# A change to a kernel

A Trainium2 kernel in raw Bass. Each change is traced through the code before it is run; then its result is given, and at the end why.

## The inputs

From the reference program:

~~~python
D_MODEL = 1024
BATCH = 1
SEQ = 512
DEPTH = 1
CHUNK = 64
PLE_DIM = 256
POOL_WIDTH = D_MODEL // 4
POOL_GROUPS = 4
POOL_GROUP_DIM = POOL_WIDTH // POOL_GROUPS
POOL_WINDOWS = (2, 4, 8, 16)
ATTN_HEAD_DIM = 64
ATTN_HEADS = (3 * D_MODEL // 8) // ATTN_HEAD_DIM
ATTN_WIDTH = ATTN_HEADS * ATTN_HEAD_DIM
N_PREV_CHUNKS = 8
BAND_CHUNKS = N_PREV_CHUNKS + 1
REL_CLIP = 128
SSM_WIDTH = D_MODEL - POOL_WIDTH - ATTN_WIDTH
SSM_GROUP_DIM = 16
SSM_GROUPS = SSM_WIDTH // SSM_GROUP_DIM
SSM_STATE = 64
MIX_WIDTH = POOL_WIDTH + ATTN_WIDTH + SSM_WIDTH
IN_PROJ_WIDTH = POOL_WIDTH + 3 * ATTN_WIDTH + SSM_WIDTH
N_EXPERTS = 16
N_EXPERT_GROUPS = 4
EXPERTS_PER_GROUP = N_EXPERTS // N_EXPERT_GROUPS
TOP_K = 2
D_EXPERT = D_MODEL // 4
DN_ALPHA = (2 * DEPTH) ** 0.25
DN_BETA = (8 * DEPTH) ** -0.25
NORM_EPS = 1e-5
kernel_name = 'hybrid_pool_chunkattn_s5_grouped_moe'
~~~

The reference program's inputs, by name, type and shape:

~~~text
x: float32 [1, 512, 1024]
p: float32 [1, 1, 512, 256]
w_in: float32 [1, 1024, 1792]
w_out: float32 [1, 1024, 1024]
w_pool: float32 [1, 4, 64, 64]
pool_scale: float32 [1, 256]
rel_bias: float32 [1, 6, 257]
ssm_a_re: float32 [1, 24, 64]
ssm_a_im: float32 [1, 24, 64]
ssm_log_dt: float32 [1, 24]
ssm_b_re: float32 [1, 24, 64, 16]
ssm_b_im: float32 [1, 24, 64, 16]
ssm_c_re: float32 [1, 24, 16, 64]
ssm_c_im: float32 [1, 24, 16, 64]
ssm_d: float32 [1, 384]
w_glu: float32 [1, 384, 384]
b_glu: float32 [1, 384]
g_pool: float32 [1, 256]
g_attn: float32 [1, 384]
g_ssm: float32 [1, 384]
ln1_g: float32 [1, 1024]
ln1_b: float32 [1, 1024]
ln2_g: float32 [1, 1024]
ln2_b: float32 [1, 1024]
w_router: float32 [1024, 16]
router_bias: float32 [16]
w_exp_gate: float32 [1, 16, 1024, 256]
w_exp_up: float32 [1, 16, 1024, 256]
w_exp_down: float32 [1, 16, 256, 1024]
w_ple_gate: float32 [1, 1024, 1024]
w_ple_proj: float32 [1, 256, 1024]
~~~

## The kernel

This version passes the check below. Parts that the changes do not touch are left out, as marked.

~~~python
from contextlib import ExitStack
import numpy as np
import concourse.bass as bass
from concourse import mybir
F32 = mybir.dt.float32
F32R = mybir.dt.float32r
I32 = mybir.dt.int32
ALU = mybir.AluOpType
ACT = mybir.ActivationFunctionType
AX = mybir.AxisListType
P = 128
D = 1024
T = 512
NT = T // P
KD = D // P
POOL_W, ATT_W, SSM_W = 256, 384, 384
IN_W = POOL_W + 3 * ATT_W + SSM_W
HEADS, HD = 6, 64
# ... lines 19 to 41 left out
NG = Q + G
C_ARE, C_AIM, C_LDT = 0, NG, 2 * NG
C_BRE = 3 * NG
C_BIM = C_BRE + NG * GD
C_CA = C_BIM + NG * GD
C_CB = C_CA + G * GD
SSM_COLS = C_CB + G * GD
V_D, V_BG, V_GAIN, V_PS, V_RB, V_RC = 0, 3, 6, 14, 16, 32
VEC_COLS = 38
FIRST_K = (0, 1, 2, 4, 6, KD)
QK_ORDER = (("q", 0), ("q", 1), ("q", 2), ("k", 0), ("k", 1), ("k", 2))
QK_BANKS = (3, 4, 5, 6, 1, 2)
POOL_BANKS = (7, 0)
# ... lines 55 to 61 stand in the diff
GLU_BANKS = (1, 2, 4)
PROB_AT = {0: 0, 2: 128, 3: 512, 1: 1024}
SCORE_AT = ({0: (1, 0), 2: (1, 128), 3: (2, 0), 1: (3, 0)},
            {0: (4, 0), 2: (4, 128), 3: (5, 0), 1: (3, 256)})
WO_SPLIT = (5, 6, 7, 0, 1)
MIX_AT = ((0, 1), (5, 6, 7), (2, 3, 4))
WO_AT = ((2, 1, 6), (7, 0, 3))
PG_AT, PP_AT = (2, 7), (1, 0)
PG_FIRST, PG_ORDER = (0, 1, 2), (5, 6, 7, 4, 3)
B_ROUTER, B_COUNT = 6, 3
B_TOK, B_GU, B_ACT, B_DN = (4, 5), (3, 6), (7, 0), (1, 2)
OH_BANKS = ((3, 6), (7, 0), (1, 2), (4, 5))
PT_AT = {0: 0, 1: 512, 3: 896, 2: 1024}
PT_BANKS = (0, 6, 3)
PT_UNITS = [((0,), 0, 512), ((1, 3), 512, 512), ((2,), 1024, 256)]
def trunk(nc, io, out):
    with ExitStack() as ctx:
# ... lines 79 to 83 left out
        RA = sb("region_a", [P, 14336])
# ... lines 85 to 87 left out
        RF = sb("region_f", [P, 4096])
        RG = sb("region_g", [P, 4096])
# ... lines 90 to 98 left out
        ln_mv = sb("ln_mv", [P, NT, 2])
        ln_rs = sb("ln_rs", [P, NT, 2])
        att_mx = sb("att_mx", [P, HEADS, NT])
        att_sm = sb("att_sm", [P, HEADS, NT])
# ... lines 103 to 105 left out
        w_ssm = RA[:, O_SSM:O_SSM + KD * 384].rearrange("p (k n) -> p k n", k=KD)
        w_q = RA[:, O_Q:O_Q + KD * 384].rearrange("p (k n) -> p k n", k=KD)
        w_k = RA[:, O_K:O_K + KD * 384].rearrange("p (k n) -> p k n", k=KD)
        w_v = RA[:, O_V:O_V + KD * 384].rearrange("p (k n) -> p k n", k=KD)
        w_up = RA[:, O_PL:O_PL + KD * 256].rearrange("p (k n) -> p k n", k=KD)
        prob = RA[:, 0:7680].rearrange("p (r n) -> p r n", r=HEADS)
        w_glu = RA[:, 12288:13440].rearrange("p (k n) -> p k n", k=3)
# ... lines 113 to 135 left out
        rbias = RF[:, 0:1536].rearrange("p (h n) -> p h n", h=HEADS)
        rot = RF[:, 1536:3096].rearrange("p (r q c) -> p r q c", r=2, q=Q)
        decay = RF[:, 3096:3864]
        xh = RF[:, :].rearrange("p (t d) -> p t d", t=NT)
# ... lines 140 to 142 left out
        probT = [home.rearrange("p (r n) -> p r n", r=2) for home in (RG[:, 0:2560], RA[:, 0:2560], RA[:, 2560:5120])]
# ... lines 144 to 164 left out
        sq2 = RA[:, 9216:10240].rearrange("p (r n) -> p r n", r=2)
        ebuf = [RA[:, 0:6144], RB[:, 0:6144], RA[:, 6144:12288], RC[:, 0:6144]]
# ... lines 167 to 173 left out
        pg_hi = over("ple_gate_upper", KD * D, A0 + 4 * 6144)
        pg_lo = over("ple_gate_lower", KD * D, C0)
        H_AT = (A0 + 4 * 4096, R0, R0 + 4 * 2048, B0 + 4 * 6144)
        h_hi = [over(f"hidden_upper{t}", D, H_AT[t]) for t in range(NT)]
        h_lo = [over(f"hidden_lower{t}", D, H_AT[t] + 4 * D) for t in range(NT)]
        gu_lo = [over(f"gate_up_lower{b}", 2 * KD * DE, E0[b]) for b in range(4)]
        wg_hi = over("glu_upper", 3 * SSM_W, A0 + 4 * 7680)
        wg_lo = over("glu_lower", 3 * SSM_W, A0 + 4 * 12288)
# ... lines 182 to 184 left out
        dn_lo = [over(f"down_lower{b}", 2 * D, E0[b] + 4 * 4096) for b in range(4)]
# ... lines 186 to 190 left out
        wo_hi = {k: over(f"out_upper{k}", D, at) for k, at in
                 ((0, A0), (1, A0 + 4 * D), (5, A0 + 4 * 2 * D), (6, A0 + 4 * 3 * D), (7, H0 + 4 * 6144))}
        wo_lo = {k: over(f"out_lower{k}", D, B0 + 4 * D * k) for k in WO_SPLIT}
# ... lines 194 to 204 left out
        bank = [ctx.enter_context(nc.psum_tensor(f"bank{i}", [P, 512], F32)) for i in range(8)]
# ... lines 206 to 209 left out
        h_d = dram("h_scratch", (T, D))
        inv_d = dram("slot_scratch", (SLOT_TILES * P, 2), I32)
        zero_d = dram("zero_scratch", (P, D))
        ye_d = dram("expert_scratch", (2 * T, D))
# ... lines 214 to 231 left out
        y_one = RA[:, 6144:8192].rearrange("p (t d) -> p t d", t=2)
        t_iota = RH[:, 7168:7168 + T]
        onehot = [over(f"onehot{i}", T, C0 + 4 * (8192 + i * T)) for i in range(LATE)]
        yl_hi = [over(f"late_upper{i}", D, B0 + 4 * (2 * i * D)) for i in range(LATE)]
        yl_lo = [over(f"late_lower{i}", D, B0 + 4 * ((2 * i + 1) * D)) for i in range(LATE)]
# ... lines 237 to 239 left out
        io_o = sb("io_o", [P, OVER])
        wgt = sb("wgt", [P, 2, NT])
        S = {n: sem(n) for n in (
            "xw_hi_set xw_lo_set x_in4 wq_in wo_hi_set wo_lo_set pe_mix wpg0_in x_in0 x_in1 x_in2 x_in3 wqk_in wv_in wup_in small_in par_in rb_in gp_in wglu_in rc_in "
            "wo_in wpg_in wpp_in ln_in xh_in "
            "const_set dve_step act_step gp_step uT_done qk_done pool_in_done v_done rates_in bx_ready bxT_done "
            "kern_in kern_done rot_ready xrot_done "
            "u_out u_back m0_in s_ready s_moved y_evac y_out y_back yin_ready gelu_done glu_lo_set glu_sig ssm_done "
            "pool_ready pool_mixed pe_u pe_qk pe_pool pe_v pe_bxT pe_kern pe_x pe_s pe_pt pe_pv pe_pm pe_y "
            "pe_glu s_read s_max p_exp p_norm pt_evac pv_evac sq_done sq_added pe_sq rms_sqrt x_scaled wo_read pe_wo "
            "ang trig rt_by_token sel_ready gu_hi_set gu_lo_set z_ready ln_sqrt h_ready pe_hT hT_evac h_out0 h_out1 h_out2 h_out3 pe_rt sig_rt pe_cnt slots_ready inv_put "
            "inv_back tok_ready ye_zero ple_hi_set ple_lo_set pe_pg pe_pp ple_sig ple_done "
# ... lines 252 to 258 stand in the diff
        eu_v = io["w_exp_up"].rearrange("e (p k) n -> e p (k n)", k=KD)
        ed_v = io["w_exp_down"].rearrange("e (p k) n -> e p (k n)", k=2)
        @block.sync
        def _(sp):
            def load(dst, src, signal):
                sp.dma_start(dst, src).then_inc(S[signal], 16)
            xv = io["xT"].rearrange("(p k) t -> p k t", k=KD)
            for i in range(5):
                ks = slice(FIRST_K[i], FIRST_K[i + 1])
                load(xT[:, ks, :], xv[:, ks, :], f"x_in{i}")
                load(w_ssm[:, ks, :], w_in_v[:, ks, POOL_W + 3 * ATT_W:IN_W], f"x_in{i}")
            load(w_q, w_in_v[:, :, POOL_W:POOL_W + ATT_W], "wq_in")
            load(par[:, C_BRE:SSM_COLS], io["ssm_par"][:, C_BRE:SSM_COLS], "par_in")
# ... lines 272 to 274 left out
            load(w_v, w_in_v[:, :, POOL_W + 2 * ATT_W:POOL_W + 3 * ATT_W], "wv_in")
            sp.wait_ge(S["rot_ready"], 2)
            sp.dma_start(zero_d, RH[:, 3072:3072 + D]).then_inc(S["ye_zero"], 16)
# ... lines 278 to 291 left out
            load(w_glu, io["w_glu"].rearrange("(k p) n -> p k n", p=P), "wglu_in")
# ... lines 293 to 301 left out
            sp.wait_ge(S["s_read"], HEADS)
            load(xh, io["x"].rearrange("(t p) d -> p t d", p=P), "xh_in")
# ... lines 304 to 322 left out
            for t in range(NT):
                sp.wait_ge(S["h_ready"], t + 1)
                sp.dma_start(h_d[t * P:(t + 1) * P, :], xh[:, t, :]).then_inc(S[f"h_out{t}"], 16)
# ... lines 326 to 354 left out
            sp.wait_ge(S["y_in0"], 32)
# ... lines 356 to 370 left out
            for t in range(NT - 1):
                sp.wait_ge(S["o_dve"], t + 1)
                sp.dma_start(out[t * P:(t + 1) * P, :], xh[:, t, :]).then_inc(S["out_st"], 16)
            for half in range(2):
                cols = slice(half * 512, half * 512 + 512)
                sp.wait_ge(S["o_dve"], NT + half)
                sp.dma_start(out[(NT - 1) * P:NT * P, cols], xh[:, NT - 1, cols]).then_inc(S["out_st"], 16)
            sp.wait_ge(S["out_st"], 16 * (NT + 1))
        @block.gpsimd
        def _(gp):
            n = [0]
            def link(ins):
                n[0] += 1
                ins.then_inc(S["gp_step"], 1)
                gp.wait_ge(S["gp_step"], n[0])
# ... lines 386 to 413 left out
            while m < NC:
# ... lines 415 to 428 left out
                link(g.tensor_tensor(orr, orr, t, ALU.subtract))
# ... lines 430 to 443 left out
            gp.wait_ge(S["pool_in_done"], 2)
# ... lines 445 to 459 left out
            g.tensor_tensor(a, a, plT, ALU.subtract).then_inc(S["pool_ready"], 1)
# ... lines 461 to 464 left out
            def scale_x(t):
                g.tensor_scalar(xh[:, t, :], xh[:, t, :], ALPHA, None, ALU.mult).then_inc(S["x_scaled"], 1)
# ... lines 467 to 485 left out
            def gather(dst, idx, signal):
                gp.indirect_dma_start(out=dst, out_offset=None, in_=h_d,
                                      in_offset=bass.IndirectOffsetOnAxis(ap=idx, axis=0),
                                      bounds_check=T - 1, oob_is_err=False).then_inc(S[signal], 16)
            def scatter(idx, src, signal):
                gp.indirect_dma_start(out=ye_d, out_offset=bass.IndirectOffsetOnAxis(ap=idx, axis=0),
                                      in_=src, in_offset=None,
                                      bounds_check=2 * T - 1, oob_is_err=False).then_inc(S[signal], 16)
# ... lines 494 to 512 left out
            gp.wait_ge(S["y_in0"], 32)
            for t in range(2, NT):
                gp.dma_start(xh[:, t, :], yv[t, 0], accum_op=ALU.add).then_inc(S[f"y_in{t}"], 16)
            with gp.If(n_over > 0):
# ... lines 517 to 519 left out
                gp.wait_ge(S["one_added"], 1)
                for c in range(2 * NT):
                    gp.dma_start(ye_d[c * P:(c + 1) * P, :], zero_d).then_inc(S["o_acc"], 16)
                gp.wait_ge(S["o_acc"], 16 * 2 * NT)
# ... lines 524 to 533 left out
                for k in range(2):
                    for t in range(NT):
                        gp.dma_start(xh[:, t, :], yv[t, k], accum_op=ALU.add).then_inc(S["o_acc"], 16)
                    gp.wait_ge(S["o_acc"], 16 * NT * (3 + k))
        @block.scalar
        def _(ac):
            a = nc.scalar
            n = [0]
            def link(ins):
                n[0] += 1
                ins.then_inc(S["act_step"], 1)
                ac.wait_ge(S["act_step"], n[0])
# ... lines 546 to 556 left out
            for i in range(3):
                ac.wait_ge(S[f"x_in{2 + i}"], 32)
                k = slice(2 + 2 * i, 4 + 2 * i)
                a.activation(ux_hi[:, 2 * i * T:2 * (i + 1) * T].rearrange("p (k t) -> p k t", k=2), xT[:, k, :], ACT.Copy).then_inc(S["xw_hi_set"], 1)
                a.activation(uw_hi[:, 2 * i * SSM_W:2 * (i + 1) * SSM_W].rearrange("p (k n) -> p k n", k=2), w_ssm[:, k, :],
                             ACT.Copy).then_inc(S["xw_hi_set"], 1)
            ac.wait_ge(S["wq_in"], 16)
            a.activation(qw_hi[:].rearrange("p (k n) -> p k n", k=6), w_q[:, 2:KD, :], ACT.Copy).then_inc(S["xw_hi_set"], 1)
            ac.wait_ge(S["small_in"], 32)
            for m in range(2):
                link(a.activation(ps_gain[:, m:m + 1], vec[:, V_PS + m:V_PS + m + 1], ACT.Copy, scale=gain(m)))
            ac.wait_ge(S["par_in"], 16)
            link(a.activation(par[64:P, C_CA:C_CB], par[64:P, C_CA:C_CB], ACT.Copy, scale=-1.0))
            link(a.activation(par[:, C_CB:SSM_COLS], par[:, C_CB:SSM_COLS], ACT.Copy, scale=-1.0))
            a.activation(cp[:, :, 0, :], par[:, C_CA:C_CB].rearrange("p (g h) -> p g h", g=G), ACT.Copy).then_inc(S["kern_in"], 1)
            for m in range(3):
                ac.wait_ge(S["pe_u"], m + 1)
                a.activation(uT[:, m, :].rearrange("p (j c) -> p j c", j=CH),
                             bank[m][:].rearrange("p (c j) -> p j c", j=CH), ACT.Copy).then_inc(S["uT_done"], 1)
# ... lines 576 to 578 left out
            def qk_copy(n):
                name, m = QK_ORDER[n]
                ac.wait_ge(S["pe_qk"], n + 1)
                a.activation((qT if name == "q" else kT)[:, m, :], bank[QK_BANKS[n]][:], ACT.Copy).then_inc(S["qk_done"], 1)
            def pool_copy(m):
                ac.wait_ge(S["pe_pool"], m + 1)
                a.activation(plT[:, m, :], bank[POOL_BANKS[m]][:], ACT.Copy).then_inc(S["pool_in_done"], 1)
            ac.wait_ge(S["wqk_in"], 16)
            a.activation(kw_hi[:].rearrange("p (k n) -> p k n", k=6), w_k[:, 2:KD, 0:P], ACT.Copy).then_inc(S["xw_hi_set"], 1)
# ... lines 588 to 594 left out
            a.activation(b_st[0:64], bb[0:64, 0, Q:NG, :], ACT.Copy).then_inc(S["kern_in"], 1)
            a.activation(b_st[64:P], bb[64:P, 1, Q:NG, :], ACT.Copy).then_inc(S["kern_in"], 1)
            qk_copy(3)
            for k in range(6):
                ac.wait_ge(S["pe_bxT"], k + 1)
                r, q = k // 3, 4 * (k % 3)
                a.activation(bxT[:, r, q:q + 4, :], bank[BXT_BANKS[k]][:].rearrange("p (q s) -> p q s", q=4),
                             ACT.Copy).then_inc(S["bxT_done"], 1)
            def exps(h):
                ac.wait_ge(S["s_max"], h + 1)
                for i in range(NT):
                    o, w = PROB_AT[i], (i + 1) * P
                    blk = prob[:, h, o:o + w]
                    last = a.activation(blk, blk, ACT.Exp, bias=att_mx[:, h, i:i + 1],
                                        accum_out=att_sm[:, h, i:i + 1])
                    if i < NT - 1:
                        link(last)
                last.then_inc(S["p_exp"], 1)
            pool_copy(0)
            for m, w in ((0, 4), (1, 2)):
                ac.wait_ge(S["pe_kern"], m + 1)
                a.activation(kern[:, 4 * m:4 * m + w], bank[KERN_BANKS[m]][:, 0:w * P].rearrange("p (n l h) -> p n l h", n=w, l=CH),
                             ACT.Copy).then_inc(S["kern_done"], 1)
            exps(0)
            exps(1)
# ... lines 620 to 625 stand in the diff
            def pt_copy(h):
                for u, (_, o, w) in enumerate(PT_UNITS):
                    k = 3 * h + u
                    ac.wait_ge(S["pe_pt"], k + 1)
                    a.activation(probT[h // 2][:, h % 2, o:o + w], bank[PT_BANKS[k % 3]][:, 0:w], ACT.Copy).then_inc(S["pt_evac"], 1)
            def pv_copy(pair, dst):
                ac.wait_ge(S["pe_pv"], pair + 1)
                a.activation(hdT[:, 2 + pair, :], bank[PV_BANKS[pair]][:], ACT.Copy, scale=gain(2 + pair)).then_inc(S["pv_evac"], 1)
                a.activation(dst, bank[PV_BANKS[pair]][:], ACT.Square).then_inc(S["sq_done"], 1)
            def gate(m):
                ac.wait_ge(S["pe_glu"], m + 1)
                a.activation(sgl[:, m, :], bank[GLU_BANKS[m]][:], ACT.Sigmoid, bias=vec[:, V_BG + m:V_BG + m + 1]).then_inc(S["glu_sig"], 1)
            def ssm_square(m, dst):
                ac.wait_ge(S["ssm_done"], 2 * m + 1)
                a.activation(dst, sgl[:, m, :], ACT.Square).then_inc(S["sq_done"], 1)
            def y_copy(m):
# ... lines 642 to 671 stand in the diff
            gate(0)
            gate(1)
            ac.wait_ge(S["pool_ready"], 1)
            ssm_square(0, ssum[1])
            gate(2)
            ssm_square(1, sq2[:, 0, :])
            for m in range(2):
                ac.wait_ge(S["pe_pm"], m + 1)
                a.activation(hdT[:, m, :], bank[PM_BANKS[m]][:], ACT.Copy, scale=ps_gain[:, m:m + 1]).then_inc(S["pool_mixed"], 1)
            ssm_square(2, sq2[:, 1, :])
            a.activation(ssum[0], bank[PM_BANKS[0]][:], ACT.Square, scale=vec[:, V_PS:V_PS + 1]).then_inc(S["sq_done"], 1)
            ac.wait_ge(S["sq_added"], 1)
            a.activation(sq2[:, 0, :], bank[PM_BANKS[1]][:], ACT.Square, scale=vec[:, V_PS + 1:V_PS + 2]).then_inc(S["sq_done"], 1)
# ... lines 685 to 691 left out
            for k in WO_SPLIT:
                a.activation(hd_hi[k][:], hdT[:, k, P:T], ACT.Copy).then_inc(S["wo_hi_set"], 1)
            ac.wait_ge(S["wo_in"], 16)
            for k in (0, 1, 5, 6, 7):
                a.activation(wo_hi[k][:], w_o[:, k, :], ACT.Copy).then_inc(S["wo_hi_set"], 1)
            def gate_upper(k):
                a.activation(pg_hi[:, k * D:(k + 1) * D], w_pg[:, k, :], ACT.Copy).then_inc(S["ple_hi_set"], 1)
# ... lines 699 to 702 left out
            for g in range(3):
                a.activation(rms_r[:, g, :], bank[4][:, g * NT:(g + 1) * NT], ACT.Sqrt, bias=eps_t[:],
# ... lines 705 to 707 left out
            def hT_copy(t):
                for u in range(2):
                    ac.wait_ge(S["pe_hT"], 2 * t + u + 1)
                    a.activation(hT[:, 4 * u:4 * u + 4, t * P:(t + 1) * P], bank[4 + u][:].rearrange("p (k t) -> p k t", k=4),
                                 ACT.Copy).then_inc(S["hT_evac"], 1)
            def hidden_upper(t):
                ac.wait_ge(S["hT_evac"], 2 * t + 2)
                a.activation(h_hi[t][:].rearrange("p (k t) -> p k t", k=KD), hT[:, :, t * P:(t + 1) * P], ACT.Copy).then_inc(S["ple_hi_set"], 1)
# ... lines 716 to 722 left out
            for t in range(NT):
                ac.wait_ge(S["z_ready"], t + 1)
                a.activation(ln_rs[:, t, 0:1], ln_mv[:, t, 1:2], ACT.Sqrt, bias=eps_t[:]).then_inc(S["ln_sqrt"], 1)
# ... lines 726 to 736 left out
            a.activation(rtT, bank[B_ROUTER][:], ACT.Copy).then_inc(S["sig_rt"], 1)
# ... lines 738 to 741 left out
            def hgT_copy(e, r):
                ac.wait_ge(S["pe_hgT"], e + 1)
                a.activation(hgT[:, r, 0:2, :], bank[B_TOK[0]][:, 0:2 * P].rearrange("p (k s) -> p k s", k=2), ACT.Copy)
                a.activation(x_hi[r][:, 0:2 * P], bank[B_TOK[0]][:, 2 * P:4 * P], ACT.Copy).then_inc(S["hgT_evac"], 1)
                a.activation(x_hi[r][:, 2 * P:6 * P], bank[B_TOK[1]][:], ACT.Copy).then_inc(S["hgT_evac"], 1)
            def gate_up_upper(b, loads):
                ac.wait_ge(S[f"e_in{b}"], 48 * loads)
                for c in range(KS // 2):
                    at = (KD - KS + 2 * c) * DE
                    a.activation(gu_hi[:].rearrange("p (u n) -> p u n", u=2)[:, :, 2 * c * DE:2 * (c + 1) * DE],
                                 ebuf[b][:, 0:4096].rearrange("p (u n) -> p u n", u=2)[:, :, at:at + 2 * DE], ACT.Copy).then_inc(S["gu_hi_set"], 1)
            def expert(e, b, loads, last=False):
                r = b % 2
                if last:
                    ac.wait_ge(S[f"e_in{b}"], 48 * loads)
                    ac.wait_ge(S["pe_dn"], NE - 3)
                    a.activation(dn_hi_last[:], ebuf[b][:, 4096:6144], ACT.Copy).then_inc(S["dn_hi_set"], 1)
# ... lines 759 to 764 left out
                a.activation(act_hi[r][:], bank[B_ACT[r]][:, 0:DE], ACT.Copy).then_inc(S["aT_hi"], 1)
# ... lines 766 to 768 left out
                a.activation(dn_hi[:], ebuf[b][:, 4096:6144], ACT.Copy).then_inc(S["dn_hi_set"], 1)
            def y_copy(e, halves):
# ... lines 771 to 774 left out
                for half in halves:
                    a.activation(y_e[b][:, half * 512:half * 512 + 512], bank[B_DN[half]][:], ACT.Copy,
                                 scale=inv_w[:, e, 1:2]).then_inc(S["ye_evac"], 1)
            def late_upper(i, half, banks):
                a.activation(yl_hi[i][:, half * 512:half * 512 + 512], bank[banks[half]][:], ACT.Copy,
# ... lines 780 to 793 left out
                ac.wait_ge(S["pe_dn"], NE + half)
                late_upper(1, half, B_TOK)
            n_over = ac.value_load(over_i[0:1, 0:1], min_val=0, max_val=OVER)
            with ac.If(n_over > 0):
                with ac.Fori(0, OVER) as o:
                    with ac.If(o < n_over):
                        ac.wait_ge(S["o_pe"], 4 * o + 1)
                        for u in range(2):
                            a.activation(hgT[:, 0, 4 * u:4 * u + 4, :], bank[B_TOK[u]][:].rearrange("p (k s) -> p k s", k=4),
                                         ACT.Copy).then_inc(S["o_act"], 1)
                        ac.wait_ge(S["o_pe"], 4 * o + 2)
                        a.activation(act_e[:, 0, 0, :], bank[B_GU[0]][:, 0:DE], ACT.Silu).then_inc(S["o_act"], 1)
                        ac.wait_ge(S["o_pe"], 4 * o + 3)
# ... lines 807 to 815 stand in the diff
                deviation(t)
        @block.tensor
        def _(pe):
            mm = nc.tensor.matmul
            def project(bank_i, w, m, signal):
                for k in range(KD):
                    last = mm(bank[bank_i][:], w[:, k, m * P:(m + 1) * P], xT[:, k, :], start=(k == 0), stop=(k == KD - 1))
                last.then_inc(S[signal], 1)
            pe.wait_ge(S["gp_step"], 2)
            for _ in range(7):
                mm(bank[7][:, 0:P], ones[:], ones[:], start=True, stop=True)
            for k in range(2):
                pe.wait_ge(S[f"x_in{k}"], 32)
# ... lines 829 to 847 left out
            def qk_split(n, w, w_hi, w_lo, width, parts):
                _, m = QK_ORDER[n]
# ... lines 850 to 860 left out
            def v_tile(t, bank_i):
                for k in range(KD):
                    last = mm(bank[bank_i][:, 0:ATT_W], xT[:, k, t * P:(t + 1) * P], w_v[:, k, :], start=(k == 0), stop=(k == KD - 1))
                last.then_inc(S["pe_v"], 1)
# ... lines 865 to 884 left out
            def products(pair):
                for r in range(2):
                    for q in range(Q):
                        if q % 6 == 0:
                            for signal, count in pair[2 * r + q // 6]:
                                pe.wait_ge(S[signal], count)
                        for h in range(2):
                            last = mm(bank[X_BANKS[r][q // 6]][64 * h:64 * h + 64, (q % 6) * NC:(q % 6 + 1) * NC], bxT[:, r, q, 64 * h:64 * h + 64],
                                      uch[:, 2 * q + h, :], start=True, stop=True)
                last.then_inc(S["pe_x"], 1)
            def turn_probs(h):
                pe.wait_ge(S["p_norm"], h + 1)
# ... lines 897 to 903 stand in the diff
                    c = 0
                    for j in tiles:
                        for i in range(j, NT):
                            o = PROB_AT[i] + j * P
                            last = nc.tensor.transpose(bank[PT_BANKS[k % 3]][:, c:c + P], prob[:, h, o:o + P], ident[:])
                            c += P
                    last.then_inc(S["pe_pt"], 1)
            def weigh_values(pair):
                for j in range(NT):
                    o = PT_AT[j]
                    for odd in range(2):
                        h = 2 * pair + odd
                        last = mm(bank[PV_BANKS[pair]][64 * odd:64 * odd + 64, j * P:T], vN[:, j, h * HD:(h + 1) * HD],
                                  probT[pair][:, odd, o:o + T - j * P], start=(j == 0), stop=(j == NT - 1))
# ... lines 918 to 928 left out
            for n, (signal, count) in enumerate([("uT_done", 3), ("uT_done", 3), ("qk_done", 4), ("bxT_done", 1), ("bxT_done", 2), ("bxT_done", 3)]):
                pe.wait_ge(S[signal], count)
# ... lines 931 to 935 left out
            pe.wait_ge(S["s_read"], 2)
            for n in range(G // 4):
                for i in range(4):
                    g, at = 4 * n + i, 32 * i
                    last = mm(bank[KERN_BANKS[n // 4]][at:at + GD, (n % 4) * P:(n % 4 + 1) * P], b_st[:, g, :],
                              cp[:, g, 0:CH, :].rearrange("p l h -> p (l h)"), start=True, stop=True, tile_position=(0, at))
                if n in (3, 5):
                    last.then_inc(S["pe_kern"], 1)
            pe.wait_ge(S["u_back"], 16)
            products([[("s_read", 2)], [("pool_in_done", 1)], [("bxT_done", 5)], [("bxT_done", 6)]])
            pe.wait_ge(S["kern_done"], 1)
            qk(4)
            pe.wait_ge(S["kern_done"], 2)
            qk(5)
            pe.wait_ge(S["xrot_done"], 1)
# ... lines 951 to 960 stand in the diff
                    dst = bank[Y_BANKS[m]][:, i * NC:(i + 1) * NC]
                    mm(dst, m0[:, g].rearrange("p l h -> p (l h)"), uch[:, g, :], start=True, stop=False)
                    last = mm(dst, cp[:, g, 1:CH + 1, :].rearrange("p l h -> p (l h)"), s_in[:, g, :], start=False, stop=True)
# ... lines 964 to 973 stand in the diff
            v_tile(2, V_BANKS[2])
            turn_probs(2)
            turn_probs(3)
            v_tile(3, V_BANKS[3])
            turn_probs(4)
            turn_probs(5)
            def glu(m, bank_i):
                for k in range(3):
                    w = slice(k * SSM_W + m * P, k * SSM_W + (m + 1) * P)
                    x = slice(k * T, (k + 1) * T)
                    mm(bank[bank_i][:], wg_hi[:, w], gelu_hi[:, x], start=(k == 0), stop=False)
                    mm(bank[bank_i][:], wg_hi[:, w], gelu_lo[:, x], start=False, stop=False)
                    last = mm(bank[bank_i][:], wg_lo[:, w], gelu_hi[:, x], start=False, stop=(k == 2))
                last.then_inc(S["pe_glu"], 1)
            def mix_part(t, half, group, then=None):
                for i, k in enumerate(MIX_AT[group]):
# ... lines 990 to 993 left out
                return last
            def mix_split(t, half, group):
                ks = MIX_AT[group]
                terms = [(x[k], w[k]) for x, w in ((hd_hi, wo_hi), (hd_lo, wo_hi), (hd_hi, wo_lo)) for k in ks]
                for i, (x, w) in enumerate(terms):
                    mm(bank[WO_AT[half][group]][:], x[:, (t - 1) * P:t * P], w[:, half * 512:half * 512 + 512],
                       start=(i == 0), stop=(i == len(terms) - 1))
            def sum_squares(group, t):
                return mm(bank[4][:, group * NT + t:group * NT + t + 1], ssum[group][:, t * P:(t + 1) * P], ones[:, 0:1], start=True, stop=True)
            pe.wait_ge(S["glu_lo_set"], 4)
            pe.wait_ge(S["v_done"], 3)
            for m in range(3):
# ... lines 1006 to 1012 stand in the diff
            for pair in range(3):
                weigh_values(pair)
            pe.wait_ge(S["wo_in"], 16)
            pe.wait_ge(S["pool_mixed"], 2)
            pe.wait_ge(S["glu_sig"], 3)
            pe.wait_ge(S["sq_added"], 3)
            mix_part(0, 0, 0, lambda i: sum_squares(0, i))
            mix_part(0, 1, 0, lambda i: sum_squares(0, 2 + i)).then_inc(S["pe_mix"], 1)
            pe.wait_ge(S["ssm_done"], 6)
            mix_part(0, 0, 1, lambda i: sum_squares(1, i))
            mix_part(0, 1, 1, lambda i: sum_squares(1, 3) if i == 0 else None).then_inc(S["pe_mix"], 1)
            pe.wait_ge(S["pv_evac"], 3)
# ... lines 1025 to 1037 left out
            def turn_h(t):
                pe.wait_ge(S["h_ready"], t + 1)
                for u in range(2):
# ... lines 1041 to 1044 left out
                    for i in range(4):
                        last = nc.tensor.transpose(bank[4 + u][:, i * P:(i + 1) * P], xh[:, t, 4 * u + i:D:KD], ident[:])
                    last.then_inc(S["pe_hT"], 1)
            def ple_gate(k):
# ... lines 1049 to 1055 left out
                for c in range(KD):
                    w = slice(c * D + half * 512, c * D + half * 512 + 512)
# ... lines 1058 to 1105 left out
            def turn_tokens(r):
                for k in range(KD):
                    last = nc.tensor.transpose(bank[B_TOK[k // 4]][:, (k % 4) * P:(k % 4 + 1) * P], hg[:, r, k:D:KD], ident[:])
# ... lines 1109 to 1139 left out
            def down_split(b, r, w_hi=dn_hi, banks=B_DN, signal=None):
                w_lo = dn_lo[b]
                for half in range(2):
                    terms = [(k, x, w) for x, w in ((act_hi, w_hi), (act_hi, w_lo), (act_lo, w_hi)) for k in range(2)]
                    for i, (k, x, w) in enumerate(terms):
                        if signal is not None and half == 0 and i == 4:
                            pe.wait_ge(S["aT_evac"], NE)
                        last = mm(bank[banks[half]][:], x[r][:, k * P:(k + 1) * P], w[:, k * D + half * 512:k * D + half * 512 + 512],
                                  start=(i == 0), stop=(i == len(terms) - 1))
                    if signal is not None:
                        last.then_inc(S[signal], 1)
# ... lines 1151 to 1208 left out
            def to_tokens(t, half, i, start, stop):
                for n_, y in enumerate((yl_hi[i], yl_lo[i])):
# ... lines 1211 to 1246 left out
        def _(dv):
# ... lines 1248 to 1250 left out
            def link(ins):
                n[0] += 1
                ins.then_inc(S["dve_step"], 1)
                dv.wait_ge(S["dve_step"], n[0])
            def cmul(o_r, o_i, a_r, a_i, b_r, b_i, t):
                link(tt(t, a_i, b_i, ALU.mult))
                link(tt(o_r, a_r, b_r, ALU.mult))
                link(tt(o_r, o_r, t, ALU.subtract))
# ... lines 1259 to 1281 left out
            def u_lower(i):
                k = slice(2 + 2 * i, 4 + 2 * i)
                dv.wait_ge(S["xw_hi_set"], 2 * i + 1)
                tt(ux_lo[:, 2 * i * T:2 * (i + 1) * T].rearrange("p (k t) -> p k t", k=2), xT[:, k, :],
                   ux_hi[:, 2 * i * T:2 * (i + 1) * T].rearrange("p (k t) -> p k t", k=2), ALU.subtract).then_inc(S["xw_lo_set"], 1)
                dv.wait_ge(S["xw_hi_set"], 2 * i + 2)
                tt(uw_lo[:, 2 * i * SSM_W:2 * (i + 1) * SSM_W].rearrange("p (k n) -> p k n", k=2), w_ssm[:, k, :],
                   uw_hi[:, 2 * i * SSM_W:2 * (i + 1) * SSM_W].rearrange("p (k n) -> p k n", k=2), ALU.subtract).then_inc(S["xw_lo_set"], 1)
# ... lines 1290 to 1307 left out
            link(tt(c3, c3, nr, ALU.subtract))
# ... lines 1309 to 1318 left out
            tt(qw_lo[:].rearrange("p (k n) -> p k n", k=6), w_q[:, 2:KD, :], qw_hi[:].rearrange("p (k n) -> p k n", k=6),
               ALU.subtract).then_inc(S["xw_lo_set"], 1)
# ... lines 1321 to 1328 left out
            tt(kw_lo[:].rearrange("p (k n) -> p k n", k=6)[:, :, 0:P], w_k[:, 2:KD, 0:P], kw_hi[:].rearrange("p (k n) -> p k n", k=6),
               ALU.subtract).then_inc(S["xw_lo_set"], 1)
# ... lines 1331 to 1346 left out
            def add_bias(h):
# ... lines 1348 to 1353 left out
                for i in range(NT):
                    (b, c), o = SCORE_AT[h % 2][i], PROB_AT[i]
                    old = max(i - 1, 0) * P
                    near = (i + 1) * P - old
                    if old:
                        ts(prob[:, r, o:o + old], bank[b][:, c:c + old], HD ** -0.5,
                           vec[:, V_RC + h:V_RC + h + 1], ALU.mult, ALU.add)
                    last = stt(prob[:, r, o + old:o + old + near], bank[b][:, c + old:c + old + near], HD ** -0.5,
                               rbias[:, h, 256 - near:256], ALU.mult, ALU.add)
                last.then_inc(S["s_read"], 1)
            def row_max(h):
                dv.wait_ge(S["s_read"], h + 1)
# ... lines 1366 to 1370 left out
            def normalise(h):
                dv.wait_ge(S["p_exp"], h + 1)
                r = h
                link(v.reciprocal(att_sm[:, r, :], att_sm[:, r, :]))
                for i in range(NT):
                    o, w = PROB_AT[i], (i + 1) * P
                    last = ts(prob[:, r, o:o + w], prob[:, r, o:o + w], att_sm[:, r, i:i + 1], None, ALU.mult)
                last.then_inc(S["p_norm"], 1)
# ... lines 1379 to 1400 left out
            last.then_inc(S["xrot_done"], 1)
            dv.wait_ge(S["xrot_done"], 1)
            link(tt(x_rot[:, 0, :], x_rot[:, 0, :], x_tmp[:, 0, :], ALU.add))
            link(tt(x_rot[:, 1, :], x_rot[:, 1, :], x_tmp[:, 1, :], ALU.subtract))
# ... lines 1405 to 1411 left out
            link(v.memset(s_i[:, :, 0:1], 0.0))
            link(tt(s_r[:, :, c1_], r_r[:, :, c0], cosv[:, :, c0], ALU.mult))
            link(tt(tq[:, :, c1_], r_i[:, :, c0], sinv[:, :, c0], ALU.mult))
            link(tt(s_r[:, :, c1_], s_r[:, :, c1_], tq[:, :, c1_], ALU.subtract))
            link(tt(s_i[:, :, c1_], r_i[:, :, c0], cosv[:, :, c0], ALU.mult))
            link(tt(tq[:, :, c1_], r_r[:, :, c0], sinv[:, :, c0], ALU.mult))
            tt(s_i[:, :, c1_], s_i[:, :, c1_], tq[:, :, c1_], ALU.add).then_inc(S["s_ready"], 1)
            normalise(0)
            normalise(1)
            add_bias(2)
            add_bias(3)
            row_max(2)
# ... lines 1424 to 1440 stand in the diff
            for m in range(3):
                dv.wait_ge(S["glu_sig"], m + 1)
                tt(sgl[:, m, :], geluT[:, m, :], sgl[:, m, :], ALU.mult).then_inc(S["ssm_done"], 1)
                dv.wait_ge(S["ssm_done"], 2 * m + 1)
                ts(hdT[:, 5 + m, :], sgl[:, m, :], vec[:, V_GAIN + 5 + m:V_GAIN + 6 + m], None, ALU.mult).then_inc(S["ssm_done"], 1)
            def gate_lower(k):
                tt(pg_lo[:, k * D:(k + 1) * D], w_pg[:, k, :], pg_hi[:, k * D:(k + 1) * D], ALU.subtract).then_inc(S["ple_lo_set"], 1)
            def gate_lower_of(i):
                dv.wait_ge(S["ple_hi_set"], i + 1)
                gate_lower(PG_ORDER[i])
            def out_lower(k, i):
                dv.wait_ge(S["wo_hi_set"], i)
                tt(wo_lo[k][:], w_o[:, k, :], wo_hi[k][:], ALU.subtract).then_inc(S["wo_lo_set"], 1)
            dv.wait_ge(S["wpg0_in"], 16)
            dv.wait_ge(S["pe_glu"], 3)
            for k in PG_FIRST:
                link(v.tensor_copy(pg_hi[:, k * D:(k + 1) * D], w_pg[:, k, :]))
                gate_lower(k)
            for i, k in enumerate(WO_SPLIT):
                dv.wait_ge(S["wo_hi_set"], i + 1)
                tt(hd_lo[k][:], hdT[:, k, P:T], hd_hi[k][:], ALU.subtract).then_inc(S["wo_lo_set"], 1)
# ... lines 1462 to 1472 left out
            def normalise_rows(t, signal, sqrt_signal, count):
                link(v.reciprocal(ln_rs[:, t, 1:2], ln_rs[:, t, 0:1]))
                link(ts(xh[:, t, :], xh[:, t, :], ln_mv[:, t, 0:1], ln_rs[:, t, 1:2], ALU.subtract, ALU.mult))
                link(tt(xh[:, t, :], xh[:, t, :], lng, ALU.mult))
                tt(xh[:, t, :], xh[:, t, :], lnb, ALU.add).then_inc(S[signal], 1)
            def hidden_lower(t):
                dv.wait_ge(S["ple_hi_set"], len(PG_ORDER) + t + 1)
                tt(h_lo[t][:].rearrange("p (k t) -> p k t", k=KD), hT[:, :, t * P:(t + 1) * P],
                   h_hi[t][:].rearrange("p (k t) -> p k t", k=KD), ALU.subtract).then_inc(S["ple_lo_set"], 1)
            for t in range(NT):
                dv.wait_ge(S["x_scaled"], t + 1)
                for half_ in range(2):
                    dv.wait_ge(S["pe_wo"], 2 * t + half_ + 1)
                    cols = slice(half_ * 512, half_ * 512 + 512)
                    for group in range(3):
                        last = stt(xh[:, t, cols], bank[WO_AT[half_][group]][:], rms_r[:, group, t:t + 1], xh[:, t, cols], ALU.mult, ALU.add)
# ... lines 1489 to 1492 left out
                    link(v.bn_stats(ln_st[:, t, 6 * half_:6 * half_ + 6], xh[:, t, cols]))
                v.bn_aggr(ln_mv[:, t, :], ln_st[:, t, :]).then_inc(S["z_ready"], 1)
# ... lines 1495 to 1505 left out
            def ple_sum(k):
# ... lines 1507 to 1514 left out
                stt(xh[:, t, cols], xh[:, t, cols], ALPHA, ple_t[:, cols], ALU.mult, ALU.add).then_inc(S["ple_done"], 1)
# ... lines 1516 to 1580 left out
            link(tt(base, cum, more, ALU.subtract))
# ... lines 1582 to 1584 left out
            link(tt(cnt, e_off[:], base, ALU.subtract))
# ... lines 1586 to 1617 left out
            def gate_up_lower(e, b):
                dv.wait_ge(S["hgT_evac"], 2 * e + 2)
                r = b % 2
                tt(x_lo[:, 0:2 * P], bank[B_TOK[0]][:, 2 * P:4 * P], x_hi[r][:, 0:2 * P], ALU.subtract)
                tt(x_lo[:, 2 * P:6 * P], bank[B_TOK[1]][:], x_hi[r][:, 2 * P:6 * P], ALU.subtract).then_inc(S["gu_lo_set"], 1)
# ... lines 1623 to 1625 left out
                for c in range(KS // 2):
                    dv.wait_ge(S["gu_hi_set"], KS // 2 * e + c + 1)
                    at = (KD - KS + 2 * c) * DE
                    tt(w_lo[:, :, at:at + 2 * DE], w[:, :, at:at + 2 * DE], w_hi[:, :, 2 * c * DE:2 * (c + 1) * DE], ALU.subtract).then_inc(S["gu_lo_set"], 1)
            def lower_parts(e, b):
                dv.wait_ge(S["aT_hi"], e + 1)
                tt(act_lo[b % 2][:], bank[B_ACT[b % 2]][:, 0:DE], act_hi[b % 2][:], ALU.subtract).then_inc(S["aT_evac"], 1)
                dv.wait_ge(S["dn_hi_set"], e + 1)
                tt(dn_lo[b][:], ebuf[b][:, 4096:6144], dn_hi[:], ALU.subtract).then_inc(S["dn_lo_set"], 1)
            def step(e, b, last=False):
# ... lines 1636 to 1639 left out
                else:
                    dv.wait_ge(S["dn_hi_set"], NE)
                    tt(dn_lo[b][:], ebuf[b][:, 4096:6144], dn_hi_last[:], ALU.subtract).then_inc(S["dn_lo_set"], 1)
                    dv.wait_ge(S["aT_hi"], NE)
                    tt(act_lo[b % 2][:], bank[B_ACT[b % 2]][:, 0:DE], act_hi[b % 2][:], ALU.subtract).then_inc(S["aT_evac"], 1)
# ... lines 1645 to 1651 left out
            def late_lower(i, half, banks):
                dv.wait_ge(S["yh_set"], 2 * i + half + 1)
                cols = slice(half * 512, half * 512 + 512)
                stt(yl_lo[i][:, cols], bank[banks[half]][:], inv_w[:, NE - LATE + i, 1:2], yl_hi[i][:, cols],
                    ALU.mult, ALU.subtract).then_inc(S["yl_set"], 1)
# ... lines 1657 to 1661 left out
            for i, banks in enumerate((B_DN, B_TOK)):
# ... lines 1663 to 1665 left out
            dv.wait_ge(S["y_in0"], 32)
            tt(xh[:, 0, :], xh[:, 0, :], y_one[:, 0, :], ALU.add).then_inc(S["one_added"], 1)
            dv.wait_ge(S["one_added"], 1)
            n_over = dv.value_load(over_i[0:1, 0:1], min_val=0, max_val=OVER)
            dv.wait_ge(S["ye_out0"], 16 * NE // 4)
            with dv.If(n_over > 0):
# ... lines 1672 to 1683 left out
                dv.wait_ge(S["o_acc"], 16 * NT * 4)
            dv.wait_ge(S["ln_in"], 64)
            def combine(t):
# ... lines 1687 to 1689 left out
                for half in range(2):
                    cols = slice(half * 512, half * 512 + 512)
                    link(stt(xh[:, t, cols], bank[OH_BANKS[t][half]][:], 1.0, xh[:, t, cols], ALU.mult, ALU.add,
                             accum_out=ln_st[:, t, half:half + 1]))
                ts(ln_mv[:, t, 0:1], ln_st[:, t, 0:1], ln_st[:, t, 1:2], -1.0 / D, ALU.add, ALU.mult).then_inc(S["z2_ready"], 1)
            def centred(t):
                return RE[:, t * D:(t + 1) * D]
            def centre(t):
                dv.wait_ge(S["z2_ready"], t + 1)
                link(stt(centred(t), xh[:, t, :], ln_mv[:, t, 0:1], lng2, ALU.add, ALU.mult))
            def scale(t):
                dv.wait_ge(S["ln_sqrt"], NT + t + 1)
                link(v.reciprocal(ln_rs[:, t, 1:2], ln_rs[:, t, 0:1]))
                for cols in ((slice(0, D),) if t < NT - 1 else (slice(0, 512), slice(512, D))):
                    stt(xh[:, t, cols], centred(t)[:, cols], ln_rs[:, t, 1:2], lnb2[:, cols], ALU.mult, ALU.add).then_inc(S["o_dve"], 1)
# ... lines 1705 to 1716 left out
def _lay_out(inputs):
# ... lines 1718 to 1742 left out
    return {
        "xT": a["x"][0].T, "x": a["x"][0], "pT": a["p"][0, 0].T, "w_in": a["w_in"][0][:, projected], "w_out": a["w_out"][0][mixed],
        "w_pool": a["w_pool"][0], "rel_tab": tab.transpose(1, 0, 2), "ssm_par": par, "vec": vec, "rcnt": rcnt,
        "w_glu": a["w_glu"][0][order][:, order], "w_router": a["w_router"],
# ... lines 1747 to 1750 left out
def kernel(**inputs):
# ... lines 1752 to 1756 left out
    out = nc.dram_tensor("out", (T, D), F32, kind="ExternalOutput").ap()
    trunk(nc, io, out)
    r = run_bass_kernel_spmd(nc, [{"in_" + k: v for k, v in arrays.items()}], core_ids=[0])
    return r.results[0]["out"].reshape(1, T, D)
~~~

## The check

Each version is built for the chip and then run in the instruction-level simulator with its race detector on. The run must end, and the outputs must be finite and agree with the reference within bounds. A version can fail by a data race, a semaphore race, a deadlock, NaN or inf, wrong values, a read of memory that it has not written, or a refusal by the build. The simulator fills memory that was never written with NaN and refuses most reads of bytes that still belong to an earlier tile.

## Change 1, to the kernel above

~~~diff
--- before.py
+++ after.py
@@ -55,7 +55,7 @@
 BXT_BANKS = (7, 0, 6, 7, 0, 6)
 KERN_BANKS = (1, 2)
 X_BANKS = ((3, 7), (0, 6))
-V_BANKS = (7, 1, 2, 5)
+V_BANKS = (6, 7, 2, 5)
 PM_BANKS = (7, 0)
 Y_BANKS = (7, 0, 6)
 PV_BANKS = (5, 6, 3)
@@ -252,7 +252,7 @@
             "e_in0 e_in1 e_in2 e_in3 hg_in0 hg_in1 hg_in2 hg_in3 ye_out0 ye_out1 ye_out2 ye_out3 pe_hgT hgT_evac pe_gu silu_done a_ready "
             "pe_aT aT_evac pe_dn ye_evac yh_set yl_set y2_in "
             "o_vec o_in o_hg o_act o_pe o_out o_round aT_hi dn_hi_set dn_lo_set "
-            "y_in0 y_in1 y_in2 y_in3 o_acc z2_ready one_added var2_done o_dve out_st").split()}
+            "y_in0 y_in1 y_in2 y_in3 o_acc z2_ready one_added pt_moved o_dve out_st").split()}
         block = ctx.enter_context(nc.Block())
         w_in_v = io["w_in"].rearrange("(p k) n -> p k n", k=KD)
         eg_v = io["w_exp_gate"].rearrange("e (p k) n -> e p (k n)", k=KD)
@@ -620,6 +620,8 @@
             qk_copy(4)
             qk_copy(5)
             pool_copy(1)
+            ac.wait_ge(S["wglu_in"], 16)
+            a.activation(wg_hi[:], w_glu.rearrange("p k n -> p (k n)"), ACT.Copy).then_inc(S["gelu_done"], 1)
             def v_copy(t):
                 ac.wait_ge(S["pe_v"], t + 1)
                 a.activation(vN[:, t, :], bank[V_BANKS[t]][:, 0:ATT_W], ACT.Copy).then_inc(S["v_done"], 1)
@@ -642,30 +644,26 @@
                 ac.wait_ge(S["pe_y"], m + 1)
                 a.activation(y_ch[:, 8 * m:8 * m + 8, :], bank[Y_BANKS[m]][:].rearrange("p (g c) -> p g c", g=8),
                              ACT.Copy).then_inc(S["y_evac"], 1)
+            v_copy(0)
             exps(2)
             exps(3)
             ac.wait_ge(S["s_moved"], 64)
             for m in range(3):
                 y_copy(m)
-            exps(4)
-            v_copy(0)
-            exps(5)
             v_copy(1)
             pt_copy(0)
             pt_copy(1)
+            exps(4)
+            exps(5)
             for m in range(3):
                 ac.wait_ge(S["yin_ready"], m + 1)
                 a.activation(geluT[:, m, :].rearrange("p (c j) -> p c j", j=CH),
                              yT[:, m, :].rearrange("p (j c) -> p c j", j=CH), ACT.Gelu_apprx_tanh).then_inc(S["act_step"], 1)
-            v_copy(2)
-            pt_copy(2)
-            pt_copy(3)
             n[0] += 3
             ac.wait_ge(S["act_step"], n[0])
-            ac.wait_ge(S["wglu_in"], 16)
-            a.activation(wg_hi[:], w_glu.rearrange("p k n -> p (k n)"), ACT.Copy).then_inc(S["gelu_done"], 1)
             for m in range(3):
                 a.activation(gelu_hi[:, m * T:(m + 1) * T], geluT[:, m, :], ACT.Copy).then_inc(S["gelu_done"], 1)
+            v_copy(2)
             v_copy(3)
             pt_copy(4)
             pt_copy(5)
@@ -807,9 +805,8 @@
                         a.activation(act_e[:, 0, 2, :], bank[B_ACT[0]][:, 0:DE], ACT.Copy).then_inc(S["o_act"], 1)
             def deviation(t):
                 ac.wait_ge(S["z2_ready"], t + 1)
-                a.activation(RA[:, (8 + t) * D:(9 + t) * D], xh[:, t, :], ACT.Square, bias=ln_mv[:, t, 0:1],
-                             accum_out=ln_mv[:, t, 1:2]).then_inc(S["var2_done"], 1)
-                ac.wait_ge(S["var2_done"], t + 1)
+                link(a.activation(RA[:, (8 + t) * D:(9 + t) * D], xh[:, t, :], ACT.Square, bias=ln_mv[:, t, 0:1],
+                                  accum_out=ln_mv[:, t, 1:2]))
                 a.activation(ln_rs[:, t, 0:1], ln_mv[:, t, 1:2], ACT.Sqrt, bias=eps_t[:], scale=1.0 / D).then_inc(S["ln_sqrt"], 1)
             a.preload_act_table(ACT.Sqrt)
             for t in range(NT):
@@ -897,7 +894,11 @@
                 for u, (tiles, _, _) in enumerate(PT_UNITS):
                     k = 3 * h + u
                     if k >= 3:
-                        pe.wait_ge(S["pt_evac"], k - 2)
+                        old = k - 3
+                        if 6 <= old < 12:
+                            pe.wait_ge(S["pt_moved"], old - 5)
+                        else:
+                            pe.wait_ge(S["pt_evac"], old + 1 if old < 6 else old - 5)
                     else:
                         signal, count = (("y_evac", 2), ("y_evac", 3), ("s_read", HEADS))[k]
                         pe.wait_ge(S[signal], count)
@@ -951,10 +952,12 @@
             project(POOL_BANKS[1], w_up, 1, "pe_pool")
             pe.wait_ge(S["qk_done"], 6)
             scores(1)
+            pe.wait_ge(S["wv_in"], 16)
+            v_tile(0, V_BANKS[0])
             pe.wait_ge(S["s_moved"], 64)
             pe.wait_ge(S["m0_in"], 16 * CH * 2)
             pe.wait_ge(S["gp_in"], 16 * (4 + CH * 2))
-            for m, (signal, count) in enumerate([("xrot_done", 1), ("pool_in_done", 2), ("xrot_done", 1)]):
+            for m, (signal, count) in enumerate([("xrot_done", 1), ("pool_in_done", 2), ("v_done", 1)]):
                 pe.wait_ge(S[signal], count)
                 for i in range(8):
                     g = 8 * m + i
@@ -964,10 +967,7 @@
                 last.then_inc(S["pe_y"], 1)
             pe.wait_ge(S["s_read"], 4)
             scores(2)
-            pe.wait_ge(S["wv_in"], 16)
             pe.wait_ge(S["y_evac"], 1)
-            v_tile(0, V_BANKS[0])
-            pe.wait_ge(S["s_read"], 5)
             v_tile(1, V_BANKS[1])
             turn_probs(0)
             turn_probs(1)
@@ -1006,7 +1006,8 @@
                 glu(m, GLU_BANKS[m])
             pe.wait_ge(S["pool_ready"], 1)
             pe.wait_ge(S["gp_in"], 64)
-            pe.wait_ge(S["pt_evac"], 3 * HEADS)
+            pe.wait_ge(S["pt_evac"], 12)
+            pe.wait_ge(S["pt_moved"], 6)
             for m in range(2):
                 mm(bank[PM_BANKS[m]][:], w_pl[:, m, :], pl_s[:, 0, m, :], start=True, stop=True).then_inc(S["pe_pm"], 1)
             pe.wait_ge(S["v_done"], 4)
@@ -1424,17 +1425,22 @@
             row_max(3)
             normalise(2)
             normalise(3)
+            dv.wait_ge(S["gelu_done"], 1)
+            tt(wg_lo[:], w_glu.rearrange("p k n -> p (k n)"), wg_hi[:], ALU.subtract).then_inc(S["glu_lo_set"], 1)
             add_bias(4)
             add_bias(5)
             row_max(4)
             row_max(5)
-            normalise(4)
             dv.wait_ge(S["y_back"], 48)
             for m in range(3):
                 stt(yT[:, m, :], uT[:, m, :], vec[:, V_D + m:V_D + m + 1], yT[:, m, :], ALU.mult, ALU.add).then_inc(S["yin_ready"], 1)
+            normalise(4)
             normalise(5)
-            dv.wait_ge(S["gelu_done"], 1)
-            tt(wg_lo[:], w_glu.rearrange("p k n -> p (k n)"), wg_hi[:], ALU.subtract).then_inc(S["glu_lo_set"], 1)
+            for h in (2, 3):
+                for u, (_, o, w) in enumerate(PT_UNITS):
+                    k = 3 * h + u
+                    dv.wait_ge(S["pe_pt"], k + 1)
+                    v.tensor_copy(probT[h // 2][:, h % 2, o:o + w], bank[PT_BANKS[k % 3]][:, 0:w]).then_inc(S["pt_moved"], 1)
             for m in range(3):
                 dv.wait_ge(S["gelu_done"], m + 2)
                 tt(gelu_lo[:, m * T:(m + 1) * T], geluT[:, m, :], gelu_hi[:, m * T:(m + 1) * T], ALU.subtract).then_inc(S["glu_lo_set"], 1)
~~~

### Trace

1. The hunks, in order.
- `V_BANKS` goes from (7, 1, 2, 5) to (6, 7, 2, 5).
- Semaphore list: `var2_done` leaves, `pt_moved` enters.
- ACT: the `wg_hi` copy, with its `wglu_in` wait, moves up behind `pool_copy(1)`.
- ACT: `v_copy(0)` goes before `exps(2)`. `exps(4)` and `exps(5)` go behind `pt_copy(1)`. `pt_copy(2)` and `pt_copy(3)` leave. `v_copy(2)` goes behind the `gelu_hi` copies.
- ACT `deviation`: `link` replaces `var2_done`.
- PE `turn_probs`: bank reuse waits are split between `pt_evac` and `pt_moved`.
- PE: `v_tile(0)` goes before the y products, whose m=2 wait becomes `v_done` 1. The `s_read` 5 wait leaves.
- PE: the wait before the pool mix becomes `pt_evac` 12 and `pt_moved` 6.
- DVE: `wg_lo` moves up, `normalise(4)` goes behind the `yT` sums, and six `tensor_copy` from PSUM to `probT[1]` are added.

2. `v_tile(0)` writes bank 6. Could bank 6 still be in use? Its last tenant is X_BANKS[1][1], read by the DVE rotation. PE passes `pe.wait_ge(S["xrot_done"], 1)` before `project(POOL_BANKS[1], ...)`, so before this tile too. The old y product m=2 took bank 6 on the same count. `scores(1)` uses banks 1 to 5 by `SCORE_AT`. Its weights are covered by the moved `wv_in` wait, directly in front of the tile.

3. Bank 6 then goes to the y product m=2. ACT `v_copy(0)` reads the bank and raises `v_done` to 1, the new wait. Replacing `xrot_done` there loses nothing, since that count was already passed. Products m=0 and m=1 write banks 7 and 0, which `v_copy(0)` does not touch; m=1 still waits for `pool_in_done` 2.

4. `v_tile(1)` now writes bank 7. Y m=0 sat there and `y_copy(0)` read it; `y_evac` 1 is still waited on. The removed `s_read` 5 protected bank 1, which this tile no longer uses. The next user of bank 1 is `glu(0)`, after `turn_probs(0)` has waited for `s_read` 6. The next user of bank 7 is the pool mix, after `v_done` 3, which covers `v_copy(1)`. Bank 2 for `v_tile(2)` and bank 5 for `v_tile(3)` also follow `s_read` 6.

5. The split counts, with ACT copying heads 0, 1, 4, 5 and DVE heads 2, 3.
- k=0, 1, 2: `y_evac` 2, `y_evac` 3, `s_read` 6, for banks 0, 6, 3.
- k=3: old=0, `pt_evac` 1. k=8: old=5, `pt_evac` 6. All by heads 0 and 1.
- k=9: old=6, `pt_moved` 1. k=14: old=11, `pt_moved` 6.
- k=15: old=12, `pt_evac` 7. ACT's seventh increment is `pt_copy(4)`, u=0, which is k=12 and also bank 0. k=17: old=14, `pt_evac` 9.
Each wait names the copy that read the same bank three units earlier. The totals are 12 and 6, as the pool mix now asks, so banks 6 and 3 are free for `weigh_values`.

6. Could the DVE copies overwrite probabilities still being read? `probT[1]` is RA[0:2560], which is `prob` rows 0 and 1. The first copy waits for `pe_pt` 7, and PE reaches k=6 only after transposing heads 0 and 1; the Trainium skill's TensorE page states that matmuls complete in program order. `probT[2]`, RA[2560:5120], is written after `pe_pt` 13, when heads 2 and 3 have been read. DVE reading fp32 from PSUM into SBUF is legal. `weigh_values(1)` sees the copies through `pt_moved` 6.

7. Is there a waiting cycle? The order by hand:
- ACT `v_copy(0)` needs PE past `scores(1)`, which needs q/k copies already issued before it.
- `exps(2)` and `exps(3)` need `s_max` from `row_max(2)` and `row_max(3)`; DVE reaches these after `normalise(1)`, fed by `exps(1)`, earlier on ACT.
- DVE `wg_lo` waits for `gelu_done` 1, earlier on ACT than `exps(2)`, so already on its way.
- ACT `pt_copy(0)` needs `s_read` 6, given by `add_bias(5)`, before any DVE wait on `exps(4)`. PE needs only `p_norm` 1 and 2 there.
- DVE waits for `y_back` 48, which needs the y copies, before `pt_copy(0)` on ACT.
- `normalise(4)` and `normalise(5)` need `exps(4)` and `exps(5)`; those need `s_max` 5 and 6, already raised.
- The gelus need `yin_ready`, raised before `normalise(4)`. `v_copy(2)` needs PE past `turn_probs(1)`, fed by `pt_evac` 1 to 3.
- `v_copy(3)` needs `turn_probs(3)`, fed by `pt_moved` 1 to 3, after `normalise(5)`. ACT issued `exps(5)` long before.
- `pt_copy(4)` needs k=12, fed by `pt_moved` 4. All these links point backwards.

8. Early `wg_hi`: it writes RA[7680:8832]. Can projection weights still be read there? ACT first waits for `pe_pool` 2 in `pool_copy(1)`, and that projection follows `qk(5)` on PE, so no q, k or SSM weight read remains. `w_v` cannot lie there in the passing order, because old `wg_hi` was not ordered against `v_tile(3)`. The offsets and some views of this region are left out, so an s or y buffer there is not checkable. `wg_lo` lies over `w_glu` exactly, starting at column 12288; the in-place subtraction waits for `gelu_done` 1, and so for the only other reader.

9. The `w_glu` load is on the sync queue. Were its predecessors to wait on `y_evac`, the early ACT wait would lock. Lines 278 to 291 are left out. The printed part shows no such wait, and the nine lines after the load leave room for the y transfers.

10. `gelu_done` still counts wg first and then three `gelu_hi`, so `m + 2` fits, and `glu_lo_set` still totals 4. The `gelu_hi` copies now run before `turn_probs(2)` may have finished. Their home is left out. Rows 0 to 3 of `prob` are taken by `probT`, and the old order left `v_tile(3)` equally open. The home of `vN` is also left out.

11. The `act_step` counter: all three `exps(5)` links end before the gelus raise it by 3, and `n[0] += 3` matches. `deviation` then links: one increment, then a wait on that exact count before Sqrt reads `ln_mv[:, t, 1:2]`. The printed overflow branch increments `o_act`, not `act_step`, so a skipped branch does not disturb the count. No printed reader of `var2_done` remains; DVE `scale` waits on `ln_sqrt`.

12. Other waits on `pt_evac` 18 would hang, since its total is now 12. The one printed such wait was changed. Left-out lines cannot settle the rest.

13. Weighing: bank, count and queue order close on the printed lines. The riskiest new access is the DVE write to `probT[1]` with its bank reuse, closed by `dv.wait_ge(S["pe_pt"], k + 1)` and `pe.wait_ge(S["pt_moved"], old - 5)`. The remaining exposure is early `wg_hi` and `vN` writes over unseen overlays. The forecast is a pass.

Verdict before the run: it passes the check (chance of passing: 75 in 100).

### Result

The version passed the check. It also gave the right result on a Trainium2 chip.

## Why change 1 passed

A near version failed with a semaphore race:

~~~text
SemaphoreRace: Activation (I-965) increments semaphore 173:pt_evac from 12 to 13 and is not ordered after PE (I-1934)'s wait for it >= 11, which can be met by DVE (I-3712) (incremented it to 11) and also by this update: on hardware the wait may pass after either.
~~~

From that version to this one:

~~~diff
--- before.py
+++ after.py
@@ -253,5 +253,5 @@
             "pe_aT aT_evac pe_dn ye_evac yh_set yl_set y2_in "
             "o_vec o_in o_hg o_act o_pe o_out o_round aT_hi dn_hi_set dn_lo_set "
-            "y_in0 y_in1 y_in2 y_in3 o_acc z2_ready one_added var2_done o_dve out_st").split()}
+            "y_in0 y_in1 y_in2 y_in3 o_acc z2_ready one_added pt_moved o_dve out_st").split()}
         block = ctx.enter_context(nc.Block())
         w_in_v = io["w_in"].rearrange("(p k) n -> p k n", k=KD)
@@ -806,7 +806,6 @@
             def deviation(t):
                 ac.wait_ge(S["z2_ready"], t + 1)
-                a.activation(RA[:, (8 + t) * D:(9 + t) * D], xh[:, t, :], ACT.Square, bias=ln_mv[:, t, 0:1],
-                             accum_out=ln_mv[:, t, 1:2]).then_inc(S["var2_done"], 1)
-                ac.wait_ge(S["var2_done"], t + 1)
+                link(a.activation(RA[:, (8 + t) * D:(9 + t) * D], xh[:, t, :], ACT.Square, bias=ln_mv[:, t, 0:1],
+                                  accum_out=ln_mv[:, t, 1:2]))
                 a.activation(ln_rs[:, t, 0:1], ln_mv[:, t, 1:2], ACT.Sqrt, bias=eps_t[:], scale=1.0 / D).then_inc(S["ln_sqrt"], 1)
             a.preload_act_table(ACT.Sqrt)
@@ -896,5 +895,9 @@
                     k = 3 * h + u
                     if k >= 3:
-                        pe.wait_ge(S["pt_evac"], k - 2)
+                        old = k - 3
+                        if 6 <= old < 12:
+                            pe.wait_ge(S["pt_moved"], old - 5)
+                        else:
+                            pe.wait_ge(S["pt_evac"], old + 1 if old < 6 else old - 5)
                     else:
                         signal, count = (("y_evac", 2), ("y_evac", 3), ("s_read", HEADS))[k]
@@ -1004,5 +1007,6 @@
             pe.wait_ge(S["pool_ready"], 1)
             pe.wait_ge(S["gp_in"], 64)
-            pe.wait_ge(S["pt_evac"], 3 * HEADS)
+            pe.wait_ge(S["pt_evac"], 12)
+            pe.wait_ge(S["pt_moved"], 6)
             for m in range(2):
                 mm(bank[PM_BANKS[m]][:], w_pl[:, m, :], pl_s[:, 0, m, :], start=True, stop=True).then_inc(S["pe_pm"], 1)
@@ -1437,5 +1441,5 @@
                     k = 3 * h + u
                     dv.wait_ge(S["pe_pt"], k + 1)
-                    v.tensor_copy(probT[h // 2][:, h % 2, o:o + w], bank[PT_BANKS[k % 3]][:, 0:w]).then_inc(S["pt_evac"], 1)
+                    v.tensor_copy(probT[h // 2][:, h % 2, o:o + w], bank[PT_BANKS[k % 3]][:, 0:w]).then_inc(S["pt_moved"], 1)
             for m in range(3):
                 dv.wait_ge(S["gelu_done"], m + 2)
~~~

The copies out of the transpose banks are now shared: ACT takes heads 0, 1, 4, 5 and DVE takes heads 2, 3. Bank reuse must wait for the copy of that bank, not for a number of copies. In this version every printed `pt_evac` increment is ACT's and every printed `pt_moved` increment is DVE's. For k=13, old is 10 and `pe.wait_ge(S["pt_moved"], old - 5)` asks for 5: DVE's fifth copy, which read bank 6, the bank k=13 writes.

The near version counted both engines on `pt_evac`, with `pe.wait_ge(S["pt_evac"], k - 2)`. A wait for 11 is k=13. PE has by then issued k=12, so ACT's `pt_copy(4)` needs only `pe_pt` 13 and may run before DVE has copied old=10. Six ACT copies, four DVE copies and this one make 11 with bank 6 still unread. The message says that DVE's increment to 11 and Activation's from 12 to 13 can each meet the wait; the Activation one is likely k=12, since no unit is named. The rule comes from the message; the bank hazard follows from the code. The pool mix asks for `pt_evac` 12 and `pt_moved` 6, the two totals.

The trace in hindsight. The forecast was right. Step 5 decided it: it assigned each wait to one engine's copy, three units back in the same bank, and its counts (`pt_evac` 7 for k=15, `pt_moved` 5 between its listed 1 and 6) recompute correctly. It did not say what a shared counter would allow, but its per-engine counts close that risk. Steps 8, 9, 10 and 12 left doubts on unprinted lines: overlays in region A, waits before the `w_glu` load, the homes of `gelu_hi` and `vN`, and other `pt_evac` waits. The simulator pass found no race or hang there, and the chip run gave the right result.

To carry over. When part of a series of bank evacuations moves to a second engine, give each engine its own semaphore and recount every reuse wait as that engine's copy of the same bank; also recount the waits for the total.
